# A change to a kernel

A Trainium2 kernel in raw Bass. Each change is traced through the code before it is run; then its result is given, and at the end why.

## The inputs

From the reference program:

~~~python
D_MODEL = 1024
BATCH = 1
SEQ = 512
DEPTH = 2
DEC_BATCH = 8
DEC_SEQ = 1
PAST_LEN = 2048
PAGE_SIZE = 128
EPS = 1e-6
N_SUB = 3
MACARON_W = 0.5
D_FF = 2816
HG_HEADS = 8
HG_KEY = 128
HG_VAL = 128
HG_WIDTH = HG_HEADS * HG_VAL
HG_CHUNK = 64
SSM_HEADS = 16
SSM_HEAD_DIM = 64
SSM_INNER = SSM_HEADS * SSM_HEAD_DIM
SSM_GROUPS = 4
SSM_STATE = 128
SSM_CONV = 4
SSM_CONV_CH = SSM_INNER + 2 * SSM_GROUPS * SSM_STATE
SSM_CHUNK = 64
AB_SIZES = (HG_HEADS * HG_KEY, HG_HEADS * HG_KEY, HG_WIDTH, HG_WIDTH, SSM_INNER, SSM_CONV_CH, SSM_HEADS)
AB_IN = sum(AB_SIZES)
AB_OUT = HG_WIDTH + SSM_INNER
MLA_HEADS = 16
MLA_Q_RANK = 512
MLA_KV_RANK = 256
MLA_NOPE = 128
MLA_ROPE = 64
MLA_V = 128
MLA_SCALE = (MLA_NOPE + MLA_ROPE) ** -0.5
ROPE_THETA = 10000.0
Q_BLOCK = 128
kernel_name = "hgrn2_ssd_mla_macaron_adaln_step"
F32 = jnp.float32
~~~

The reference program's inputs, by name, type and shape:

~~~text
x_prompt: float32 [1, 512, 1024]
x_sample: float32 [8, 1, 1024]
c_prompt: float32 [1, 1024]
c_sample: float32 [8, 1024]
state_hgrn: float32 [8, 8, 128, 128]
state_ssm: float32 [8, 16, 128, 64]
state_conv: float32 [8, 3, 2048]
cache_ckv: float32 [160, 128, 256]
cache_kpe: float32 [160, 128, 64]
page_table: int32 [8, 16]
ada_w: float32 [2, 1024, 9216]
ada_b: float32 [2, 9216]
norm_pre: float32 [2, 3, 1024]
norm_post: float32 [2, 3, 1024]
ffn_wg: float32 [2, 2, 1024, 2816]
ffn_wu: float32 [2, 2, 1024, 2816]
ffn_wd: float32 [2, 2, 2816, 1024]
w_in_ab: float32 [1024, 7184]
w_out_ab: float32 [2048, 1024]
hg_lb_logits: float32 [3, 1024]
hg_norm: float32 [1024]
ssm_conv_w: float32 [4, 2048]
ssm_conv_b: float32 [2048]
ssm_dt_bias: float32 [16]
ssm_a_log: float32 [16]
ssm_d: float32 [16]
ssm_norm: float32 [1024]
mla_w_dq: float32 [1024, 512]
mla_g_q: float32 [512]
mla_w_uq: float32 [512, 3072]
mla_w_dkv: float32 [1024, 320]
mla_g_kv: float32 [256]
mla_w_uk: float32 [256, 16, 128]
mla_w_uv: float32 [256, 16, 128]
mla_w_o: float32 [2048, 1024]
~~~

## The kernel

This version passes the check below. Parts that the changes do not touch are left out, as marked.

~~~python
from contextlib import ExitStack
import numpy as np
import concourse.bass as bass
from concourse import mybir
F32 = mybir.dt.float32
F32R = mybir.dt.float32r
BF16 = mybir.dt.bfloat16
I32 = mybir.dt.int32
ALU = mybir.AluOpType
ACT = mybir.ActivationFunctionType
AX_X = mybir.AxisListType.X
P = 128
D = 1024
DC = D // P
NP_ = 512
NB = 8
# ... lines 17 to 28 left out
HD = 64
MH = 16
RC = 2
ROPE = 64
PAGE = 128
NPAGE = 16
PAST = PAGE * NPAGE
QR_ = 32
QUARTERS = P // QR_
# ... lines 38 to 40 left out
PAGE_W = 4 * PAGE + 64
SCALE = float((128 + 64) ** -0.5)
NEG = -1e30
# ... lines 44 to 54 left out
def constants():
# ... lines 56 to 72 left out
    half = ROPE // 2
# ... lines 74 to 82 left out
    own = np.full((QR_, NB, NB), NEG)
# ... lines 84 to 120 left out
def build_program(nc, A, O):
    ctx = ExitStack()
    with ctx:
        def sb(name, shape, dt=F32):
# ... lines 125 to 131 left out
        def sem(name):
            return ctx.enter_context(nc.semaphore(name))
        PS = ctx.enter_context(nc.psum_tensor("PS", [P, 8, 512], F32))
# ... lines 135 to 140 left out
        Y, (HH,) = shared("sub_out", DC * T, [("hid_hi", [P, DC, T], F32R)])
        H, Y = (t[:, :].rearrange("p (a b) -> p a b", a=DC) for t in (H, Y))
# ... lines 143 to 147 left out
        W, (_, E0L, E1B, _, E1H) = shared(
            "weight_ring", 2 * WS * P,
            [("ring0", [P, 2 * DC * P], F32), ("early0_rest", [P, DC * P], BF16), ("early1_bf", [P, DC * P], BF16),
             ("ring1", [P, 2 * DC * P], F32), ("early1_hi", [P, DC * P], F32R)])
# ... lines 152 to 166 left out
        BIG, (GH_, GB, GL, MST), (_, OCH, OCB), (_, MIX_IN, _, GHB, GHL, GWL) = shared(
            "arena", 23600,
            [("gu_hi", [P, FC, T], F32R), ("gu_bf", [P, FC, T], BF16), ("gu_rest", [P, FC, T], BF16),
             ("mod_space", [P, 3 * P + 2 * DC * NSEQ], F32)],
            [("heads", [P, 2 * DC, T], F32), ("heads_hi", [P, 2 * DC, T], F32R), ("heads_bf", [P, 2 * DC, T], BF16)],
            [("hgrn_heads", [P, DC, T], F32), ("mixer_in", [P, DC, T], F32),
# ... lines 173 to 176 left out
        def const(name, rows=P):
# ... lines 178 to 182 left out
        class Arena:
            def __init__(self, t, start=0):
                self.t, self.at = t, start
            def take(self, *shape, rows=P):
                n = int(np.prod(shape))
                ap = self.t[0:rows, self.at:self.at + n]
                self.at += n
                assert self.at <= self.t.shape[1], self.at
                if len(shape) == 1:
                    return ap
                names = "abcd"[:len(shape)]
                return ap.rearrange(f"p ({' '.join(names)}) -> p {' '.join(names)}",
                                    **{k: v for k, v in zip(names, shape)})
        NORMED = Arena(BIG).take(DC, T)
        ar = Arena(MST)
# ... lines 198 to 200 left out
        ar = Arena(BIG)
        OC = ar.take(16, T)
# ... lines 203 to 223 left out
        yar = Arena(Y.rearrange("p a b -> p (a b)"))
# ... lines 225 to 231 left out
        ar = Arena(BIG, mix0)
# ... lines 233 to 267 left out
        assert ar.at <= HGRN_END
        SEG = EV[:, :, 0:NP_]
        yar = Arena(Y.rearrange("p a b -> p (a b)"))
        SM0 = yar.take(NB, GH, HD)
        CEX = yar.take(GH, NP_)
        SUU = CEX.rearrange("p a b -> p (a b)")[:, 0:2 * T].rearrange("p (a b) -> p a b", a=2)
        EAA = const("spare")[:, 0:16 * NB]
        ar = Arena(BIG, mix0)
        GQ = ar.take(4)
        GKV = ar.take(RC)
        CKV = ar.take(RC, T)
        KPE = ar.take(T)
        QL = ar.take(RC, MH, NB)
        QPS = ar.take(MH, NB, rows=ROPE)
        OL = ar.take(RC, MH, NB)
        CKVS = ar.take(RC, P, rows=NB)
        mla0 = ar.at
        CQ = Y[:, 0:4, :]
        CQH, CQB, CQL = HH[:, 4:8, :], GHB[:, 0:4, :], GHL[:, 0:4, :]
        QPE = H
        TMP = ar.take(T)
# ... lines 289 to 295 stand in the diff
        SMX = ar.take(2, 4)
        SNB = ar.take(2, 4)
        SRS = ar.take(2, 4)
# ... lines 299 to 302 left out
        def weights_of(qb):
            start = qb * (qb + 1) // 2 * P
            return PR[:, start:start + (qb + 1) * P]
        QLB = ar.take(RC, QR_)
        QPB = ar.take(2, QR_)
        PTD = ar.take(4, P)
        PTO = ar.take(QR_, rows=NB)
        DST = ar.take(10)
        ROW = ar.take(QR_ + P, rows=1)
        PD = ar.take(4, PAGE)
        PDO = ar.take(NB, rows=QR_)
        OP = ar.take(RC * P)
        WF = W[:, :, :].rearrange("p a b -> p (a b)")
        HEAD_W = 8 * P
        MLA_CONST = _COLS["neg"][1]
        war = Arena(WF, 2 * HEAD_W)
        yar = Arena(Y.rearrange("p a b -> p (a b)"))
# ... lines 320 to 329 stand in the diff
        const_in = sem("const_in")
        wait_passed = sem("wait_passed")
        w_arrived = [sem("w_arrived0"), sem("w_arrived1")]
# ... lines 333 to 439 left out
        m_cks = sem("m_cks")
        p_qc = sem("p_qc")
        p_perm = sem("p_perm")
# ... lines 443 to 452 stand in the diff
        p_pn = sem("p_pn")
        p_pt = sem("p_pt")
        p_ptc = sem("p_ptc")
        p_o = sem("p_o")
# ... lines 457 to 465 stand in the diff
        p_kv = sem("p_kv")
        p_kvc = sem("p_kvc")
        b_bc = sem("b_bc")
# ... lines 469 to 487 left out
        def pair(bank, cols=HT, rows=P):
# ... lines 489 to 491 left out
        def apart(eng):
            eng.sem_inc(wait_passed, 1)
# ... lines 494 to 497 left out
        GROUPS = {}
# ... lines 499 to 570 left out
        def _(sp):
            sp.dma_start(CT[:, :], A["const"]).then_inc(const_in, 16)
            sp.dma_start(X[:, :, :], A["x"]).then_inc(const_in, 16)
            sp.dma_start(CR, A["c"]).then_inc(const_in, 16)
            sp.dma_start(ADB[:, :, :], A["ada_b"]).then_inc(const_in, 16)
            sp.dma_start(NPRE[:, :, :], A["norm_pre"]).then_inc(const_in, 16)
            sp.dma_start(NPOST[:, :, :], A["norm_post"]).then_inc(const_in, 16)
            sp.dma_start(TABLE[:, :], A["page_table"]).then_inc(const_in, 16)
            def load(base, i, jj, tiles, src):
                slot = (base + jj) % 2
                sp.wait_ge(w_free, i * 2 + (base + jj + 1))
                sp.dma_start(W[:, slot, 0:tiles * P], src).then_inc(w_arrived[slot], 16)
# ... lines 583 to 587 left out
            def down(s, src, tiles, first):
# ... lines 589 to 591 left out
                def ada(i, jj):
                    if s < 5:
                        sp.wait_ge(mod_sums, i * 2 + ((s + 1) * 8 + jj + 1))
                        sp.dma_start(AD[:, :], A["ada_w"][i * 2 + ((s + 1) * 8 + jj)]).then_inc(ada_arrived, 16)
                if s == 1:
                    weights(0, 0)
                    weights(0, 1)
                    sp.wait_ge(part_done, ssm_group(SG_ - 1, 5) + 3)
# ... lines 600 to 612 left out
            for layer in range(2):
                ffn_up(layer * 3, layer * 2)
                down(layer * 3, A["ffn_wd"], FC, layer * 2 * DC)
                if layer == 0:
                    with sp.Fori(0, HG) as h:
                        for jj in range(2):
                            load(LOADS["hgrn"], h, jj, 16, A["w_hgrn"][h * 2 + jj])
                    with sp.Fori(0, SG_) as g:
                        for jj in range(2):
                            load(LOADS["ssm"], g, jj, 24, A["w_ssm"][g * 2 + jj])
                    down(1, A["w_out_ab"], 16, 0)
                else:
                    base = LOADS["latent"]
                    load(base, 0, 0, 16, A["mla_dq"][0])
                    load(base, 0, 1, 16, A["mla_dq"][1])
                    load(base, 0, 2, 24, A["mla_dkv"])
                    with sp.Fori(0, MH // 4) as i:
                        for jj in range(2):
                            load(LOADS["pairs"], i, jj, 24, A["mla_pairs"][i * 2 + jj])
                    base = LOADS["heads"]
                    sp.wait_ge(w_free, base + 2)
                    def head_weights(i, jj):
                        slot = (base + jj) % 2
                        sp.wait_ge(w_free, i * 2 + (base + jj + 1))
                        sp.dma_start(WF[:, slot * HEAD_W:(slot + 1) * HEAD_W],
# ... lines 638 to 647 stand in the diff
                        for jj in range(2):
                            pages_of(i, jj)
                            head_weights(i, jj + 2)
                    for jj in range(2):
                        pages_of(NB // 2 - 1, jj)
                    sp.wait_ge(k_free[0], NB // 2 + 1)
                    sp.wait_ge(w_free, LOADS["uv"] + 2)
# ... lines 655 to 660 stand in the diff
        @block.gpsimd
        def _(pool):
            pool.sem_inc(s_stored, 1)
            pool.sem_inc(st_ok, 1)
            pool.sem_inc(cv_ok, 1)
            pool.wait_ge(part_done, after_down(0))
            pool.wait_ge(acc_ready, 2)
            pool.dma_start(LB, A["lb_logits"]).then_inc(vec_in, 16)
            pool.dma_start(HVEC[:, 2, :], A["hg_norm"]).then_inc(vec_in, 16)
            pool.dma_start(CT2[:, :], A["mixer_const"]).then_inc(vec_in, 16)
            pool.dma_start(MSK[:, :, :], A["masks"]).then_inc(vec_in, 16)
            with pool.Fori(0, HG) as h:
                pool.wait_ge(h_done, h + 1)
                apart(pool)
                pool.dma_start(S0, A["state_hgrn"][h]).then_inc(s_loaded, 16)
                pool.wait_ge(h_s, h + 1)
                apart(pool)
                pool.dma_start(O["hgrn_prompt"][h], ST[:, NCH - 1, :]).then_inc(out_stored, 16)
                pool.wait_ge(s_new, h + 1)
                apart(pool)
                pool.dma_start(O["hgrn_sample"][h], S0).then_inc(out_stored, 16)
                pool.wait_ge(out_stored, h * 32 + 32)
                pool.sem_inc(s_stored, 1)
            pool.wait_ge(stage_done, 3 * HGRN_DONE)
            for dst, name in ((CW, "conv_w"), (DSK, "ssm_d"), (SNW, "ssm_norm"), (DTW, "w_dt"), (SMS[:, 0:2], "ssm_small")):
                pool.dma_start(dst, A[name]).then_inc(g_in, 16)
            pool.dma_start(STC, A["state_conv"][0]).then_inc(st_cin, 16)
            for g in range(SG_):
                pool.wait_ge(g_done, g + 1)
                pool.dma_start(SM0, A["state_ssm"][g]).then_inc(st_in, 16)
# ... lines 691 to 696 left out
                pool.sem_inc(cv_ok, 1)
                pool.wait_ge(g_conv, g * 4 + 4)
                if g + 1 < SG_:
                    pool.dma_start(STC, A["state_conv"][g + 1]).then_inc(st_cin, 16)
# ... lines 701 to 705 left out
                pool.sem_inc(st_ok, 1)
            pool.wait_ge(part_done, after_down(3))
            pool.wait_ge(acc_ready, 8)
            pool.dma_start(GQ, A["mla_gq"]).then_inc(m_cks, 16)
            pool.dma_start(GKV, A["mla_gkv"]).then_inc(m_cks, 16)
            pool.dma_start(CT2[:, MLA_CONST:], A["mixer_const"][:, MLA_CONST:]).then_inc(m_cks, 16)
            pool.wait_ge(m_norm, 4)
            pool.dma_start(O["ckv"], CKV).then_inc(out_stored, 16)
            pool.dma_start(O["kpe"], KPE[0:ROPE, :]).then_inc(out_stored, 16)
# ... lines 715 to 721 left out
        def _(pe):
            fence = fencer(pe)
            pe.sem_inc(w_free, 2)
# ... lines 725 to 937 left out
            def hgrn():
# ... lines 939 to 941 left out
                def head(h, more):
# ... lines 943 to 1033 left out
            def ssm():
# ... lines 1035 to 1039 left out
                product(0, [DTW[:, k, :] for k in range(DC)], rows_of(MIX_IN, DC), rows=16).then_inc(d_pe, 1)
# ... lines 1041 to 1053 left out
                def group_of_heads(g, more):
# ... lines 1055 to 1099 left out
                    for j in range(GH):
                        lo = (j % 2) * HD
# ... lines 1102 to 1128 left out
            def mla():
# ... lines 1130 to 1154 left out
                for c in range(3):
                    pe.wait_ge(m_copy, c + 2)
                    product(2 * (c + 1), tiles(slot, c * DC, DC), rows_of(H, DC)).then_inc(m_proj, 1)
                    if c == 0:
                        pe.wait_ge(m_copy, 4)
                        product(0, [ONES] * 4, rows_of(Y[:, 4:8, :], 4)).then_inc(m_ss, 1)
# ... lines 1161 to 1167 left out
                def queries(i, jj):
# ... lines 1169 to 1182 left out
                    for hh in range(2):
                        for r in range(RC):
                            last = pe.matmul(PS[:, 1, 3 * P + (hh * 2 + r) * NB:3 * P + (hh * 2 + r + 1) * NB],
                                             ukt[:, hh, r * P:(r + 1) * P], OC[:, i * 4 + (jj * 2 + hh), NP_:T],
                                             start=True, stop=True)
                    last.then_inc(p_ql, 1)
                def key_piece(n, hh):
                    if hh == 0:
                        w_ready(pe, LOADS["heads"], 0, n)
                    pe.wait_ge(p_kvc, 4 * n + 2 * hh)
                    for k in range(RC):
                        first = (LOADS["heads"] + n) % 2 * HEAD_W + (hh * 2 + k) * P
                        last = pe.matmul(PS[:, 4, :], WF[:, first:first + P], CKV[:, k, 0:NP_],
                                         start=(k == 0), stop=(k == RC - 1))
                    last.then_inc(p_kv, 1)
                def value_piece(n, half):
# ... lines 1199 to 1204 stand in the diff
                                             CKV[:, k, c * CH:(c + 1) * CH], uv[:, k, :],
                                             start=(k == 0), stop=(k == RC - 1))
                    last.then_inc(p_kv, 1)
# ... lines 1208 to 1221 stand in the diff
                        for qb in range(kb, 4):
                            last = pe.transpose(PS[:, kb, (qb - kb) * P:(qb - kb + 1) * P],
                                                weights_of(qb)[:, kb * P:(kb + 1) * P], IDENT)
                    last.then_inc(p_pt, 1)
                def mixed(n, hh):
                    pe.wait_ge(p_kvc, 4 * n + 4)
                    pe.wait_ge(p_ptc, n * 2 + hh + 1)
                    for kb in range(4):
                        last = pe.matmul(PS[:, 0, kb * P:NP_], VT[n % 2][:, kb, hh, :], keys_of(kb),
                                         start=(kb == 0), stop=(kb == 3))
# ... lines 1232 to 1242 stand in the diff
                                              start=(part == 0), stop=False)
                                else:
                                    half = part - RC
                                    pe.matmul(out[:, half * 64:half * 64 + 64], QPB[:, half, :],
                                              page[:, 4 * PAGE:4 * PAGE + 64], start=False, stop=(half == 1))
                    own = PS[0:QR_, 7, 256:256 + NB]
                    for r in range(RC):
                        pe.matmul(own, QLB[:, r, :], CKV[:, r, NP_:T], start=(r == 0), stop=False)
                    pe.matmul(own, QPB[0:ROPE, 0, :], KPE[0:ROPE, NP_:T], start=False, stop=True).then_inc(b_sc, 1)
# ... lines 1252 to 1270 stand in the diff
                    pe.wait_ge(b_row, n + 1)
                    pe.matmul(PS[:, 7, 392:393], ROW[:, QR_:QR_ + P], ONES[0:1, 0:1], start=True, stop=True)                        .then_inc(b_bc, 1)
                    pe.wait_ge(b_ex, n + 1)
                    for j in range(4):
                        pe.transpose(PS[:, 5, j * P:(j + 1) * P], PD[:, j, :], IDENT)
                    pe.transpose(PS[0:NB, 6, 0:QR_], PDO, IDENT[0:QR_, 0:QR_]).then_inc(b_pt, 1)
# ... lines 1277 to 1283 left out
                    if more:
                        key_piece(n + 1, 1)
# ... lines 1286 to 1291 left out
                    for r in range(RC):
# ... lines 1293 to 1295 left out
                with pe.Fori(0, MH // 4) as i:
                    for jj in range(2):
                        queries(i, jj)
# ... lines 1299 to 1304 stand in the diff
                last.then_inc(m_perm, 1)
                keep_busy(2, 10)
                for half in range(2):
                    key_piece(0, half)
                    value_piece(0, half)
# ... lines 1310 to 1314 left out
                for hh in range(8):
                    for k in range(RC):
                        last = pe.matmul(PS[:, 0, hh * NB:(hh + 1) * NB], W[:, slot, (k * 8 + hh) * P:(k * 8 + hh + 1) * P],
                                         OL[:, k, hh, :], start=(k == 0), stop=(k == RC - 1))
                last.then_inc(u_o, 1)
                pe.wait_ge(u_o, 1)
                pe.sem_inc(w_free, 1)
                slot = w_ready(pe, LOADS["uv"], 0, 1)
                for hh in range(8):
                    for k in range(RC):
                        last = pe.matmul(PS[:, 1, hh * NB:(hh + 1) * NB], W[:, slot, (k * 8 + hh) * P:(k * 8 + hh + 1) * P],
                                         OL[:, k, 8 + hh, :], start=(k == 0), stop=(k == RC - 1))
                last.then_inc(u_o, 1)
                pe.wait_ge(u_o, 2)
                pe.sem_inc(w_free, 1)
# ... lines 1330 to 1346 left out
        def _(act):
# ... lines 1348 to 1359 left out
            def pre_squares(n, hf, chunks):
                for c in chunks:
                    if n:
                        act.wait_ge(x_ready, piece(n - 1, hf, c))
                    act.activation(Y[:, c, side(hf)], X[:, c, side(hf)], ACT.Square).then_inc(pre_sq, 1)
# ... lines 1365 to 1370 left out
            def normed(n, hf, c):
                cols = prompt_half(hf)
# ... lines 1373 to 1382 left out
                if n == 1:
                    act.drain()
                    act.activation(GHB[:, c, side(hf)], dst[:, c, side(hf)], ACT.Copy).then_inc(bf_ready, 1)
            def cut_parts(src, hi, bf):
                act.activation(hi, src, ACT.Copy).then_inc(w_hi_ready, 1)
                act.activation(bf, src, ACT.Copy).then_inc(w_bf_ready, 1)
# ... lines 1389 to 1458 left out
            def down(s):
                stage, mixer = ("down", s), s % 3 == 1
                base, loads, _ = GROUPS[stage]
# ... lines 1462 to 1504 left out
                if mixer:
                    for c in range(2 * DC):
                        if c % DC == 0:
                            cut(0, 0, c // DC)
                        if c % 2:
                            act.activation(OCH[:, c, :], OC[:, c, :], ACT.Copy).then_inc(oc_hi, 1)
                        act.activation(OCB[:, c, :], OC[:, c, :], ACT.Copy).then_inc(oc_bf, 1)
# ... lines 1512 to 1526 left out
            def hgrn():
# ... lines 1528 to 1548 left out
                def head(h, more):
# ... lines 1550 to 1561 left out
                    act.activation(two(VF), pair(6), ACT.Copy).then_inc(h_vf, 1)
# ... lines 1563 to 1565 left out
                    act.activation(VV.rearrange("p a b -> p (a b)"), PS[:, 6, :], ACT.Copy).then_inc(h_v, 1)
# ... lines 1567 to 1575 left out
                    act.activation(KDT.rearrange("p a b -> p (a b)"), PS[:, 4, :], ACT.Copy).then_inc(h_kdt, 1)
# ... lines 1577 to 1593 left out
            def ssm():
# ... lines 1595 to 1609 left out
                act.sem_inc(g_r, 1)
                def raw(g, c, ahead=0):
                    act.wait_ge(part_done, ssm_group(g, c) + (6 * ahead + 3))
                    act.activation(two(XR[:, c, :]), pair(XBANK[c]), ACT.Copy).then_inc(g_raw, 1)
                act.wait_ge(cv_ok, 1)
                raw(0, 0)
                def group_of_heads(g, more):
# ... lines 1617 to 1627 left out
                    act.activation(BTK.rearrange("p a b -> p (a b)"), PS[:, 6, :], ACT.Copy).then_inc(g_btk, 1)
# ... lines 1629 to 1635 left out
                    for j in range(GH):
                        act.wait_ge(g_seg, g * 4 + (j + 1))
                        act.activation(SEG[:, j, :], SEG[:, j, :], ACT.Exp).then_inc(g_sege, 1)
                        if j == 1:
                            projected(g, 5)
                            act.activation(two(GZ[:, 1, :]), pair(ZBANK[1]), ACT.Copy).then_inc(g_zraw, 1)
# ... lines 1642 to 1661 left out
            def mla():
# ... lines 1663 to 1668 left out
                for c in range(4):
                    act.wait_ge(m_proj, c + 1)
                    if c % 2:
                        act.sem_inc(w_free, 1)
                    act.activation(two(CQ[:, c, :]), pair(2 * c), ACT.Copy)
                    act.activation(two(Y[:, 4 + c, :]), pair(2 * c), ACT.Square).then_inc(m_copy, 1)
# ... lines 1675 to 1687 left out
                def queries(i, jj, more):
                    n = i * 2 + jj
                    for c in range(3):
# ... lines 1691 to 1694 left out
                        act.activation(two(dst), pair(QBANK[c]), ACT.Copy).then_inc(p_qc, 1)
# ... lines 1696 to 1703 left out
                for c in range(4):
                    last = act.activation(CQB[:, c, :], CQ[:, c, :], ACT.Copy)
                last.then_inc(m_copy, 1)
                act.wait_ge(m_proj, 7)
                act.sem_inc(w_free, 1)
                act.activation(two(QR), pair(6), ACT.Copy).then_inc(m_copy, 1)
                act.wait_ge(m_ss, 2)
                inv_rms(m_root, RC * P)
                act.wait_ge(m_norm, 4)
                with act.Fori(0, MH // 4 - 1) as i:
                    for jj in range(2):
                        queries(i, jj, True)
                for jj in range(2):
                    queries(MH // 4 - 1, jj, jj == 0)
# ... lines 1718 to 1724 stand in the diff
                        act.sem_inc(w_free, 1)
                    act.activation(VT[jj % 2][:, 2 * half:2 * half + 2].rearrange("p a b c -> p (a b c)"), PS[:, 4, :],
                                   ACT.Copy).then_inc(p_kvc, 1)
                def exponentials(i, jj, hh):
                    for at, qb in enumerate((3, 2, 1, 0)):
                        act.wait_ge(p_mx, i * 16 + (jj * 8 + hh * 4 + at + 1))
                        act.activation(weights_of(qb), PS[:, qb, 0:(qb + 1) * P], ACT.Exp,
                                       bias=SNB[:, hh, qb:qb + 1], scale=SCALE,
                                       accum_out=SRS[:, hh, qb:qb + 1]).then_inc(p_pr, 1)
                def transposed(i, jj, hh):
                    act.wait_ge(p_pt, i * 4 + (jj * 2 + hh + 1))
                    for kb in range(4):
                        last = act.activation(keys_of(kb), PS[:, kb, 0:NP_ - kb * P], ACT.Copy)
# ... lines 1738 to 1747 stand in the diff
                                   scale=SCALE, accum_out=DST[:, 4:5])
                    act.activation(PDO, PDO, ACT.Exp, bias=DST[0:QR_, 3:4], scale=SCALE,
                                   accum_out=DST[0:QR_, 5:6])
                    act.drain().then_inc(b_ex, 1)
                    if more:
                        key_piece(i, jj + 1, 0)
                    mixed(i, jj, 0)
                    act.wait_ge(b_pt, n + 1)
                    act.activation(PTD.rearrange("p a b -> p (a b)"), PS[:, 5, :], ACT.Copy)
                    act.activation(PTO, PS[0:NB, 6, 0:QR_], ACT.Copy).then_inc(b_ptc, 1)
                    act.wait_ge(b_all, n + 1)
                    act.activation(DST[:, 9:10], DST[:, 2:3], ACT.Exp, bias=DST[:, 8:9], scale=SCALE).then_inc(b_w, 1)
# ... lines 1760 to 1771 stand in the diff
                    key_piece(0, 0, half)
                    value_piece(0, 0, half)
                with act.Fori(0, MH // 4 - 1) as i:
# ... lines 1775 to 1780 left out
                for n in range(2):
                    act.activation(OC[:, 8 * n:8 * n + 8, NP_:T],
                                   PS[:, n, 0:8 * NB].rearrange("p (a b) -> p a b", a=8), ACT.Copy)
# ... lines 1784 to 1804 left out
        def _(dve):
            fence = fencer(dve)
            tt, ts, stt = dve.tensor_tensor, dve.tensor_scalar, dve.scalar_tensor_tensor
            dve.sem_inc(mod_sums, 1)
            dve.sem_inc(gu_taken, 2)
            dve.sem_inc(y_taken, 2)
            dve.sem_inc(part_done, 2)
            dve.sem_inc(p_oc, 2)
            dve.sem_inc(p_qc, 3)
            dve.sem_inc(p_qp, 1)
            dve.sem_inc(p_qlt, 1)
            dve.sem_inc(h_done, 1)
            dve.sem_inc(h_ptk, 2)
            def bcast(ap, axis, n):
                ap = ap.unsqueeze(axis)
                shape = list(ap.shape)
                shape[axis] = n
                return ap.to_broadcast(shape)
            def mod_copy(s, i, jj):
                dve.wait_ge(mod_sums, i * 2 + (s * 8 + jj + 2))
                if s == 0:
                    dve.sem_inc(w_free, 1)
# ... lines 1827 to 1845 left out
            def add_half(s, hf):
# ... lines 1847 to 1849 left out
                if hf:
                    dve.sem_inc(y_taken, 1)
            def cut_of(stage):
                base = LOADS[stage]
                def cut(i, jj, j):
# ... lines 1855 to 1858 left out
                    tt(WL_[:, buf, 0:n], W[:, slot, j * DC * P:j * DC * P + n], WH[:, buf, 0:n].bitcast(F32),
                       ALU.subtract).then_inc(w_rest_ready, 1)
                    if j == per_load(stage) - 1:
                        dve.drain()
                        dve.wait_ge(w_bf_ready, g + 1)
                        dve.sem_inc(w_free, 1)
# ... lines 1865 to 1875 left out
            def pre_norm(n, hf):
                ffn = n % 3 != 1
                dst = NORMED if ffn else MIX_IN if n == 1 else H
                cols, past = prompt_half(hf), slice(NP_, T)
# ... lines 1880 to 1895 left out
                def scaled(c):
# ... lines 1897 to 1899 left out
                    else:
                        tt(dst[:, c, cols], X[:, c, cols], R[:, cols], ALU.mult).then_inc(xr_ready, 1)
                scaled(0)
                scaled(1)
                for c in range(DC):
                    if n != 4:
                        dve.wait_ge(hid_ready, piece(n, hf, c))
                    if ffn:
                        stt(HL[:, c, cols], dst[:, c, cols], MOD[:, c, 0:1], HH[:, c, cols].bitcast(F32), ALU.add,
                            ALU.subtract).then_inc(rest_ready, 1)
# ... lines 1910 to 1916 left out
            def post_norm(s, hf):
                past = slice(NP_, T)
                cols = prompt_half(hf)
# ... lines 1920 to 1924 left out
                for c in range(0, DC, 2):
# ... lines 1926 to 1928 left out
                    for cc in range(c, c + 2):
                        tt(X[:, cc, side(hf)], X[:, cc, side(hf)], Y[:, cc, side(hf)], ALU.add).then_inc(x_ready, 1)
            def cut_rest(g, src, rest, hi):
                dve.wait_ge(w_hi_ready, g + 1)
                tt(rest, src, hi.bitcast(F32), ALU.subtract).then_inc(w_rest_ready, 1)
            def cut_pair(s, n):
# ... lines 1935 to 1943 left out
                dve.sem_inc(w_free, 1)
            def ffn_up(s, f):
                cut, cut_next = cut_of(("up", s)), cut_of(("down", s))
                def finish(i, jj):
# ... lines 1948 to 1955 left out
                    tt(GL[:, n, :], gu, GH_[:, n, :].bitcast(F32), ALU.subtract).then_inc(gu_ready, 1)
# ... lines 1957 to 1980 left out
            def down(s):
# ... lines 1982 to 1994 left out
                def tail():
# ... lines 1996 to 1998 left out
                    if groups == 3:
# ... lines 2000 to 2003 left out
                        dve.sem_inc(w_free, 1)
# ... lines 2005 to 2014 left out
                if s % 3 == 1:
                    for c in range(2 * DC):
# ... lines 2017 to 2023 left out
                        tt(OCL[:, c, :], OC[:, c, :], OCH[:, c, :].bitcast(F32), ALU.subtract).then_inc(oc_rest, 1)
# ... lines 2025 to 2034 left out
            def ssm_cut(g, c, ahead=0):
# ... lines 2036 to 2038 left out
                if c % 3 == 2:
                    dve.drain()
                    dve.wait_ge(w_bf_ready, ssm_group(g, c) + (6 * ahead + 1))
                    dve.sem_inc(w_free, 1)
            def hgrn_cut(h, c, ahead=0):
# ... lines 2044 to 2046 left out
                if c in (QUERY, GATE):
                    dve.drain()
                    dve.wait_ge(w_bf_ready, hgrn_group(h, c) + (4 * ahead + 1))
                    dve.sem_inc(w_free, 1)
            def hgrn():
# ... lines 2052 to 2066 left out
                tt(LB, LB, bcast(LMX, 1, 3), ALU.subtract).then_inc(lb_exp, 1)
# ... lines 2068 to 2093 left out
                def head(h, more):
# ... lines 2095 to 2097 left out
                    tt(KD.rearrange("p (a b) -> p a b", b=CH), B4[:, :, CH - 1:CH].to_broadcast([P, NCH, CH]), B4,
                       ALU.subtract).then_inc(h_d, 1)
                    for n, m in enumerate(LEVELS):
# ... lines 2101 to 2104 left out
                        tt(d[:, :, 0, :], ref, b[:, :, 0, :], ALU.subtract).then_inc(h_d, 1)
# ... lines 2106 to 2131 left out
                    for n in range(1 + len(LEVELS)):
# ... lines 2133 to 2142 left out
                        if n == 0:
                            tt(AB, src, bcast(const("fold")[:, 0:QR_], 1, NCH), ALU.mult).then_inc(h_ptk, 1)
# ... lines 2145 to 2181 left out
            def ssm():
# ... lines 2183 to 2214 left out
                dve.sem_inc(g_done, 1)
# ... lines 2216 to 2329 left out
            def mla():
# ... lines 2331 to 2344 left out
                def pair_of_heads(i, jj, more):
# ... lines 2346 to 2350 left out
                    rotate(QPE[:, n, :], 4).then_inc(p_qp, 1)
# ... lines 2352 to 2361 left out
                    dve.sem_inc(w_free, 1)
# ... lines 2363 to 2375 left out
                rotate(KPE, 4).then_inc(m_norm, 1)
# ... lines 2377 to 2385 left out
                def row_max(n, hh, qb):
                    dve.wait_ge(p_sc, n * 8 + (hh * 4 + 4 - qb))
# ... lines 2388 to 2392 left out
                    ts(SNB[:, hh, qb:qb + 1], SMX[:, hh, qb:qb + 1], -SCALE, None, ALU.mult).then_inc(p_mx, 1)
                def normalise(n, hh, qb):
                    p = weights_of(qb)
                    dve.wait_ge(p_pr, n * 8 + (hh * 4 + 4 - qb))
                    dve.reciprocal(SRI[:, hh, qb:qb + 1], SRS[:, hh, qb:qb + 1])
                    dve.drain()
                    ts(p, p, SRI[:, hh, qb:qb + 1], None, ALU.mult).then_inc(p_pn, 1)
# ... lines 2400 to 2405 left out
                def queries(b):
                    dve.tensor_copy(QLB[:, :, 0:MH], QL[:, :, :, b])
                    dve.tensor_copy(QPB[0:ROPE, 0, 0:MH], QPS[:, :, b])
                    dve.tensor_copy(QPB[ROPE:P, 1, 0:MH], QPS[:, :, b])
                    dve.drain().then_inc(b_q, 1)
                def own_max(b):
                    dve.wait_ge(b_sc, b + 1)
                    tt(PDO, PS[0:QR_, 7, 256:256 + NB], const("own", QR_)[:, bass.ds(b * NB, NB)], ALU.add)
                    dve.reduce_max(DST[:, 0:1], PS[:, 6, :], AX_X)
                    dve.drain()
                    dve.reduce_max(DST[0:QR_, 1:2], PDO, AX_X)
# ... lines 2417 to 2421 left out
                def common_max(b):
                    dve.wait_ge(b_mt, b + 1)
                    dve.reduce_max(ROW[:, 0:QR_], PS[0:1, 7, 264:264 + P].rearrange("p (a b) -> p b a", a=QUARTERS), AX_X)
                    dve.drain()
                    ts(ROW[:, QR_:QR_ + P].rearrange("p (a b) -> p a b", a=QUARTERS),
# ... lines 2427 to 2438 stand in the diff
                    tt(DST[:, 7:8], DST[:, 7:8], DST[:, 9:10], ALU.mult)
                    dve.drain()
                    dve.wait_ge(b_o, b + 1)
# ... lines 2442 to 2459 stand in the diff
                for jj in range(2):
                    step(MH // 4 - 1, jj, jj == 0)
                fence()
# ... lines 2463 to 2558 left out
def kernel(**inputs):
# ... lines 2560 to 2564 left out
    A = {n: nc.dram_tensor(f"in_{n}", a.shape, _mybir.dt.from_np(a.dtype), kind="ExternalInput").ap()
# ... lines 2566 to 2573 left out
    def rows(a):
# ... lines 2575 to 2584 left out
~~~

## The check

Each version is built for the chip and then run in the instruction-level simulator with its race detector on. The run must end, and the outputs must be finite and agree with the reference within bounds. A version can fail by a data race, a semaphore race, a deadlock, NaN or inf, wrong values, a read of memory that it has not written, or a refusal by the build. The simulator fills memory that was never written with NaN and refuses most reads of bytes that still belong to an earlier tile.

## Change 1, to the kernel above

~~~diff
--- before.py
+++ after.py
@@ -289,7 +289,7 @@
         QR = ar.take(T)
         SQL = ar.take(2, T)
         ar = Arena(BIG, mla0)
-        KN = ar.take(2, NP_)
+        KNB, KNL = (ar.take(NP_).bitcast(BF16).rearrange("p (a b) -> p a b", a=2) for _ in range(2))
         VT = [ar.take(NCH, 2, P) for _ in range(2)]
         PR = ar.take(10 * P)
         PTR = ar.take(10 * P)
@@ -320,10 +320,16 @@
         aar = Arena(AD)
         car = Arena(PARTS)
         mar = Arena(PARTS, _WIDTH[1])
-        PAGES = [[yar.take(PAGE_W) for _ in range(7)] + [war.take(PAGE_W) for _ in range(7)]
-                 + [ar.take(PAGE_W) for _ in range(2)],
-                 [aar.take(PAGE_W) for _ in range(5)] + [car.take(PAGE_W) for _ in range(6)] + [mar.take(PAGE_W)]
-                 + [ar.take(PAGE_W) for _ in range(4)]]
+        EARLY_PAGES = [[war.take(PAGE_W) for _ in range(7)] + [ar.take(PAGE_W)],
+                       [car.take(PAGE_W) for _ in range(6)] + [mar.take(PAGE_W), ar.take(PAGE_W)]]
+        LATE_PAGES = [aar.take(PAGE_W) for _ in range(5)] + [ar.take(PAGE_W) for _ in range(3)]
+        def page_at(jj, quarter, q):
+            return (EARLY_PAGES[jj] if quarter < 2 else LATE_PAGES)[2 * q + quarter % 2]
+        har = Arena(HH.rearrange("p a b -> p (a b)"))
+        KNH, QNH, QPH, KPH = har.take(2, NP_), har.take(NP_), har.take(NP_), har.take(NP_)
+        yar = Arena(Y.rearrange("p a b -> p (a b)"), har.at)
+        QNB, QNL, KPS2 = (yar.take(NP_ // 2).bitcast(BF16) for _ in range(3))
+        QPS2 = yar.take(NP_).bitcast(BF16).rearrange("p (a b) -> p a b", a=2)
         assert car.at <= MLA_CONST
         TABLE = sb("page_table", [1, NB * NPAGE], I32)
         stage_done = sem("stage_done")
@@ -443,10 +449,6 @@
         p_qp = sem("p_qp")
         p_ql = sem("p_ql")
         p_qlt = sem("p_qlt")
-        p_v = sem("p_v")
-        p_vc = sem("p_vc")
-        p_k = sem("p_k")
-        p_kc = sem("p_kc")
         p_sc = sem("p_sc")
         p_mx = sem("p_mx")
         p_pr = sem("p_pr")
@@ -457,9 +459,15 @@
         p_oc = sem("p_oc")
         k_in = [sem("k_in0"), sem("k_in1")]
         k_free = [sem("k_free0"), sem("k_free1")]
+        k_late_in = sem("k_late_in")
+        k_late_free = sem("k_late_free")
+        key_hi = sem("key_hi")
+        key_rest_done = sem("key_rest_done")
+        rope_key_hi = sem("rope_key_hi")
+        query_hi = sem("query_hi")
+        query_rest_done = sem("query_rest_done")
         b_q = sem("b_q")
         b_sc = sem("b_sc")
-        b_mx = sem("b_mx")
         b_ex = sem("b_ex")
         b_m = sem("b_m")
         b_mt = sem("b_mt")
@@ -638,10 +646,15 @@
                                      A["mla_pairs"][i * 2 + jj][:, 12 * P:20 * P]).then_inc(w_arrived[slot], 16)
                     def pages_of(i, jj):
                         sp.wait_ge(k_free[jj], i + 1)
-                        for pg in range(NPAGE):
-                            page = sp.value_load(TABLE[0:1, bass.ds(i * (2 * NPAGE) + (jj * NPAGE + pg), 1)],
-                                                 min_val=0, max_val=A["pages"].shape[0] - 1)
-                            sp.dma_start(PAGES[jj][pg], A["pages"][page]).then_inc(k_in[jj], 16)
+                        for quarter in range(4):
+                            if quarter == 2:
+                                sp.wait_ge(k_late_free, i * 2 + (jj + 1))
+                            for q in range(QUARTERS):
+                                pg = 4 * q + quarter
+                                page = sp.value_load(TABLE[0:1, bass.ds(i * (2 * NPAGE) + (jj * NPAGE + pg), 1)],
+                                                     min_val=0, max_val=A["pages"].shape[0] - 1)
+                                sp.dma_start(page_at(jj, quarter, q), A["pages"][page])\
+                                  .then_inc(k_in[jj] if quarter < 2 else k_late_in, 16)
                     head_weights(0, 0)
                     head_weights(0, 1)
                     with sp.Fori(0, NB // 2 - 1) as i:
@@ -655,6 +668,7 @@
                     load(LOADS["uv"], 0, 0, 16, A["mla_uv"][0])
                     load(LOADS["uv"], 0, 1, 16, A["mla_uv"][1])
                     sp.wait_ge(k_free[1], NB // 2 + 1)
+                    sp.wait_ge(k_late_free, NB + 1)
                     down(4, A["mla_wo"], 16, 0)
                 ffn_up(layer * 3 + 2, layer * 2 + 1)
                 down(layer * 3 + 2, A["ffn_wd"], FC, (layer * 2 + 1) * DC)
@@ -1199,6 +1213,7 @@
                     slot = (LOADS["heads"] + n) % 2
                     uv = WF[:, slot * HEAD_W + 4 * P:(slot + 1) * HEAD_W].rearrange("p (a b) -> p a b", a=2)
                     pe.wait_ge(p_kvc, 4 * n + 2 * half + 1)
+                    pe.wait_ge(key_rest_done, 2 * n + half + 1)
                     for c in (2 * half, 2 * half + 1):
                         for k in range(RC):
                             last = pe.matmul(PS[:, 4, (c % 2) * 256:(c % 2 + 1) * 256],
@@ -1208,14 +1223,19 @@
                 def scores(n, hh):
                     lo = hh * ROPE
                     pe.wait_ge(p_kvc, 4 * n + 2 * hh + 1)
+                    pe.wait_ge(key_rest_done, 2 * n + hh + 1)
+                    pe.wait_ge(query_hi, 3 * n + hh + 2)
+                    pe.wait_ge(query_rest_done, 3 * n + hh + 2)
                     for qb in (3, 2, 1, 0):
                         if qb == 0:
                             pe.wait_ge(p_oc, n * 2 + hh + 2)
-                        pe.matmul(PS[:, qb, 0:(qb + 1) * P], OC[:, 2 * n + hh, qb * P:(qb + 1) * P],
-                                  KN[:, hh, 0:(qb + 1) * P], start=True, stop=False)
-                    for qb in (3, 2, 1, 0):
-                        pe.matmul(PS[:, qb, 0:(qb + 1) * P], QPE[lo:lo + ROPE, n, qb * P:(qb + 1) * P],
-                                  KPE[lo:lo + ROPE, 0:(qb + 1) * P], start=False, stop=True).then_inc(p_sc, 1)
+                        rows, cols = slice(qb * P, (qb + 1) * P), slice(0, (qb + 1) * P)
+                        out = PS[:, qb, cols]
+                        pe.matmul(out, QNH[:, rows], KNH[:, hh, cols], start=True, stop=False)
+                        pe.matmul(out, QPH[lo:lo + ROPE, rows], KPH[lo:lo + ROPE, cols], start=False, stop=False)
+                        pe.matmul(out, QNB[:, rows], KNL[:, hh, cols], start=False, stop=False)
+                        pe.matmul(out, QNL[:, rows], KNB[:, hh, cols], start=False, stop=False)
+                        pe.matmul(out, QPS2[:, hh, rows], KPS2[:, cols], start=False, stop=True).then_inc(p_sc, 1)
                 def transposes(n, hh):
                     pe.wait_ge(p_pn, n * 8 + hh * 4 + 4)
                     for kb in range(4):
@@ -1232,11 +1252,13 @@
                     last.then_inc(p_o, 1)
                 def page_scores(i, jj):
                     pe.wait_ge(b_q, i * 2 + (jj + 1))
-                    pe.wait_ge(k_in[jj], i * (16 * NPAGE) + 16 * NPAGE)
+                    pe.wait_ge(k_in[jj], i * (8 * NPAGE) + 8 * NPAGE)
                     for quarter in range(4):
+                        if quarter == 2:
+                            pe.wait_ge(k_late_in, (i * 2 + (jj + 1)) * (8 * NPAGE))
                         for part in range(4):
                             for q in range(QUARTERS):
-                                page = PAGES[jj][4 * q + quarter]
+                                page = page_at(jj, quarter, q)
                                 out = PS[q * QR_:(q + 1) * QR_, 6, quarter * PAGE:(quarter + 1) * PAGE]
                                 if part < RC:
                                     pe.matmul(out, QLB[:, part, :], page[:, part * PAGE:(part + 1) * PAGE],
@@ -1252,19 +1274,21 @@
                 def page_mix(i, jj):
                     pe.wait_ge(b_ptc, i * 2 + (jj + 1))
                     pe.wait_ge(b_all, i * 2 + (jj + 1))
-                    for j in range(4):
+                    for j in (2, 3, 0, 1):
                         for q in range(QUARTERS):
-                            pe.matmul(PS[q * QR_:(q + 1) * QR_, 7, 0:RC * P], PTD[:, j, q * QR_:(q + 1) * QR_],
-                                      PAGES[jj][4 * q + j][:, 2 * PAGE:4 * PAGE], start=(j == 0),
-                                      stop=(j == 3 and q > 0))
+                            last = pe.matmul(PS[q * QR_:(q + 1) * QR_, 7, 0:RC * P], PTD[:, j, q * QR_:(q + 1) * QR_],
+                                             page_at(jj, j, q)[:, 2 * PAGE:4 * PAGE], start=(j == 2),
+                                             stop=(j == 1 and q > 0))
+                        if j == 3:
+                            last.then_inc(k_late_free, 1)
                     pe.matmul(PS[0:QR_, 7, 0:RC * P], PTO, CKVS.rearrange("p a b -> p (a b)"),
                               start=False, stop=True).then_inc(b_o, 1)
                 def step(n, more):
                     scores(n, 0)
                     page_scores(n // 2, n % 2)
+                    if more:
+                        key_piece(n + 1, 0)
                     transposes(n, 0)
-                    if more:
-                        key_piece(n + 1, 0)
                     pe.wait_ge(b_m, n + 1)
                     pe.matmul(PS[0:1, 7, 264:264 + P], DST[:, 2:3], IDENT, start=True, stop=True).then_inc(b_mt, 1)
                     mixed(n, 0)
@@ -1299,6 +1323,7 @@
                 fence()
                 for bb in range(2):
                     pe.sem_inc(k_free[bb], 1)
+                pe.sem_inc(k_late_free, 1)
                 keep_busy(2, 8)
                 for r in range(RC):
                     last = pe.transpose(PS[0:NB, 5, r * P:(r + 1) * P], CKV[:, r, NP_:T], IDENT)
@@ -1718,7 +1743,17 @@
                 fence()
                 def key_piece(i, jj, hh):
                     act.wait_ge(p_kv, i * 8 + (4 * jj + 2 * hh + 1))
-                    act.activation(KN[:, hh, :], PS[:, 4, :], ACT.Copy).then_inc(p_kvc, 1)
+                    act.activation(KNH[:, hh, :], PS[:, 4, :], ACT.Copy).then_inc(key_hi, 1)
+                    act.activation(KNB[:, hh, :], PS[:, 4, :], ACT.Copy).then_inc(p_kvc, 1)
+                def query_parts(i, head):
+                    q = OC[:, i * 4 + head, 0:NP_]
+                    act.activation(QNB, q, ACT.Copy)
+                    act.activation(QNH, q, ACT.Copy).then_inc(query_hi, 1)
+                def rope_parts(i, jj):
+                    q = QPE[:, i * 2 + jj, 0:NP_]
+                    for hh in range(2):
+                        act.activation(QPS2[0:ROPE, hh, :], q[hh * ROPE:(hh + 1) * ROPE, :], ACT.Copy)
+                    act.activation(QPH, q, ACT.Copy).then_inc(query_hi, 1)
                 def value_piece(i, jj, half):
                     act.wait_ge(p_kv, i * 8 + (4 * jj + 2 * half + 2))
                     if half:
@@ -1738,10 +1773,12 @@
                     last.then_inc(p_ptc, 1)
                 def mixed(i, jj, hh):
                     act.wait_ge(p_o, i * 4 + (jj * 2 + hh + 1))
+                    apart(act)
                     act.activation(OC[:, i * 4 + (jj * 2 + hh), 0:NP_], PS[:, 0, :], ACT.Copy).then_inc(p_oc, 1)
                 def step(i, jj, more):
                     n = i * 2 + jj
                     exponentials(i, jj, 0)
+                    query_parts(i, 2 * jj + 1)
                     transposed(i, jj, 0)
                     act.wait_ge(b_m, n + 1)
                     act.activation(PD.rearrange("p a b -> p (a b)"), PS[:, 6, :], ACT.Exp, bias=DST[:, 3:4],
@@ -1760,12 +1797,18 @@
                     exponentials(i, jj, 1)
                     if more:
                         value_piece(i, jj + 1, 0)
+                        query_parts(i, 2 * jj + 2)
                     transposed(i, jj, 1)
                     if more:
                         key_piece(i, jj + 1, 1)
+                        rope_parts(i, jj + 1)
                     mixed(i, jj, 1)
                     if more:
                         value_piece(i, jj + 1, 1)
+                act.activation(KPS2[ROPE:P, :], KPE[ROPE:P, 0:NP_], ACT.Copy)
+                act.activation(KPH, KPE[:, 0:NP_], ACT.Copy).then_inc(rope_key_hi, 1)
+                query_parts(0, 0)
+                rope_parts(0, 0)
                 act.wait_ge(m_perm, 2)
                 act.activation(CKVS.rearrange("p a b -> p (a b)"), PS[0:NB, 5, 0:RC * P], ACT.Copy)
                 for half in range(2):
@@ -2427,12 +2470,25 @@
                        bcast(ROW[:, 0:QR_], 1, QUARTERS), -SCALE, None, ALU.mult).then_inc(b_row, 1)
                     dve.wait_ge(b_bc, b + 1)
                     dve.tensor_copy(DST[:, 8:9], PS[:, 7, 392:393]).then_inc(b_all, 1)
-                def combine(b, jj):
+                def key_rest(i, jj, hh):
+                    dve.wait_ge(key_hi, i * 4 + (2 * jj + hh + 1))
+                    tt(KNL[:, hh, :], PS[:, 4, :], KNH[:, hh, :].bitcast(F32), ALU.subtract).then_inc(key_rest_done, 1)
+                def query_rest(i, jj, hh):
+                    dve.wait_ge(query_hi, i * 6 + (3 * jj + 2 * hh + 1))
+                    tt(QNL, OC[:, i * 4 + (2 * jj + hh), 0:NP_], QNH.bitcast(F32), ALU.subtract).then_inc(query_rest_done, 1)
+                def rope_rest(i, jj):
+                    dve.wait_ge(query_hi, i * 6 + (3 * jj + 2))
+                    for hh in range(2):
+                        own = slice(hh * ROPE, (hh + 1) * ROPE)
+                        last = tt(QPS2[ROPE:P, hh, :], QPE[own, i * 2 + jj, 0:NP_], QPH[own, :].bitcast(F32), ALU.subtract)
+                    last.then_inc(query_rest_done, 1)
+                def page_sum(b):
                     dve.wait_ge(b_ex, b + 1)
                     tt(DST[:, 6:7], DST[:, 4:5], DST[:, 5:6], ALU.add)
                     dve.drain()
                     dve.wait_ge(b_w, b + 1)
                     tt(DST[:, 6:7], DST[:, 6:7], DST[:, 9:10], ALU.mult).then_inc(b_sum, 1)
+                def combine(b, jj):
                     dve.wait_ge(b_tot, b + 1)
                     dve.reciprocal(DST[:, 7:8], PS[:, 7, 393:394])
                     dve.drain()
@@ -2442,18 +2498,35 @@
                     dve.sem_inc(k_free[jj], 1)
                     ts(OP, PS[:, 7, 0:RC * P], DST[:, 7:8], None, ALU.mult)
                     dve.drain().then_inc(b_on, 1)
+                def page_out(b):
                     dve.wait_ge(b_oc, b + 1)
                     dve.tensor_copy(OL[:, :, :, b], PS[:, 7, 432:432 + RC * MH].rearrange("p (a b) -> p a b", a=RC))
                 def step(i, jj, more):
                     n = i * 2 + jj
                     softmax(n, 0)
                     own_max(n)
+                    query_rest(i, jj, 1)
                     common_max(n)
+                    if more:
+                        key_rest(i, jj + 1, 0)
                     softmax(n, 1)
+                    page_sum(n)
+                    if more:
+                        query_rest(i, jj + 1, 0)
+                        key_rest(i, jj + 1, 1)
                     combine(n, jj)
+                    if more:
+                        rope_rest(i, jj + 1)
+                    page_out(n)
                     if more:
                         queries(n + 1)
                 queries(0)
+                dve.wait_ge(rope_key_hi, 1)
+                tt(KPS2[0:ROPE, :], KPE[0:ROPE, 0:NP_], KPH[0:ROPE, :].bitcast(F32), ALU.subtract)
+                query_rest(0, 0, 0)
+                rope_rest(0, 0)
+                for hh in range(2):
+                    key_rest(0, 0, hh)
                 with dve.Fori(0, MH // 4 - 1) as i:
                     for jj in range(2):
                         step(i, jj, True)
~~~

### Trace

1. Hunks in order.
- Arena: `KN` (1024 fp32 words) becomes bf16 `KNB`, `KNL`, 512 words each.
- Pages: `EARLY_PAGES[jj]` (8 each), one shared `LATE_PAGES` (8); `KNH, QNH, QPH, KPH` in float32r `HH`; `QNB, QNL, KPS2, QPS2` in `Y` after `har.at`.
- Semaphores: `p_v, p_vc, p_k, p_kc, b_mx` go; `k_late_*`, `key_hi`, `key_rest_done`, `rope_key_hi`, `query_hi`, `query_rest_done` come.
- SP: page loads split early/late; final wait on `k_late_free`.
- PE: new waits; five matmuls per score bank 0-3; `page_mix` order 2,3,0,1 in bank 7; `key_piece(n + 1, 0)` moved ahead of `transposes`.
- ACT: hi and bf16 copies of keys (bank 4), queries, rope parts; `apart` in `mixed`.
- DVE: remainder subtractions; `combine` split into `page_sum`, `combine`, `page_out`.

2. Space. `har.at` = 1024+3·512 = 2560; `yar` adds 768+512, ending at 3840, under `DC*T` (4096 or more). `ar` takes 1+1+3 = 5 pages against 6 before; `war` 7, `car` 6, `mar` 1, `aar` 5 as before. Everything fits. `HH` and `Y` come from one `shared` call, and the offset keeps the two sets disjoint if the layouts coincide; `shared` is left out.

3. Late pages. `k_late_free`: PE adds 1 after the fence, then 1 per step at `j == 3`. SP waits for n+1 before late pages of step n: n=0 needs 1, n=4 needs 5 (mix of step 3 done), n=7 needs 8. The final value is 9 = `NB + 1`. `k_late_in` gains 8·16 = 128 = `8 * NPAGE` per step; PE waits (n+1)·128, and the next eight cannot be issued until PE's own mix of step n, so only step n's loads meet the count. `k_in[jj]` at (i+1)·128 is gated by `k_free[jj]` likewise. SP issues `head_weights(i, jj + 2)` after `pages_of(i, jj)`: weights n+2 follow mix n-1, while PE in step n needs only weights n+1. No cycle arises. In `page_mix`, `start=(j == 2)` marks the first matmul of each quadrant, and `j` pairs `PTD[:, j]` with `page_at(jj, j, q)`, the same page 4q+j as in `page_scores`.

4. Query counts. `query_hi`: prologue 1 (head 0), 2 (rope 0); step n adds head 2n+1 (3n+3), head 2n+2 (3n+4), rope n+1 (3n+5). DVE waits 3n+2hh+1 and 3n+2, PE waits 3n+hh+2: n=0 gives 2 and 3, n=7 gives 23 and 24, the last increment being 24. DVE's `query_rest_done` runs in the same order. ACT rewrites `QNH/QNB` after `exponentials`, which waits on `p_mx`, itself behind `p_sc` of all four banks; those scores waited for `query_rest_done`. The single buffers are covered by that chain.

5. Score arithmetic. hi·hi, bf(q)·rest(k), rest(q)·bf(k). `QPS2` holds bf(q) on 0:64 and rest(q) on 64:128; `KPS2` holds rest(k) on 0:64 and bf(k) on 64:128, so the cross terms pair correctly. `KPE[ROPE:P]` was read by the old hh=1 matmul, so it is written. `start=True` is on the first matmul of each bank only. In `rope_rest` both SBUF inputs use slice `own` and start on the same partition.

6. Bank 4 against PE. `value_piece(n, half)` now waits `key_rest_done >= 2n+half+1`, so it follows DVE's read; it also waits `p_kvc >= 4n+2half+1`, ACT's `KNB` copy. PE's overwrite is closed on both readers.

7. Bank 4 between ACT and DVE. ACT's `key_piece` issues `activation(KNH[:, hh, :], PS[:, 4, :])` with `.then_inc(key_hi, 1)`, then `activation(KNB[:, hh, :], PS[:, 4, :])` with `.then_inc(p_kvc, 1)`. DVE's `key_rest` waits `key_hi >= 4i+2jj+hh+1` and then runs `tt(KNL[:, hh, :], PS[:, 4, :], ...)`. Is this read kept apart from ACT's second read? `key_hi` rises when the first copy ends, the moment the second starts. DVE does not wait on `p_kvc`, and ACT does not wait on `key_rest_done`. Both read all 512 columns on all 128 partitions, so the same bank and quadrants. The Trainium skill, "PSUM — Partial Sum Buffer", states that two engines on one bank and quadrant at once raise a collision, ScalarE read with VectorE read included, and that colliding readers mostly get wrong data.

8. First trip by hand. DVE's prologue does the `KPS2` subtraction, `query_rest(0, 0, 0)`, `rope_rest(0, 0)`, then waits `key_hi >= 1`. ACT reaches `key_piece(0, 0, 0)` only after `m_perm >= 2` and `p_kv >= 1`, so DVE is probably already parked on the wait. The `KNH` copy ends, `key_hi` = 1, and ACT's `KNB` copy and DVE's `tt` start on bank 4 together. The same pair returns for hh=1 (`key_hi` = 2) and for every n up to `key_hi` = 16. No printed line separates them on any trip. Whether the simulator counts two reads as a conflict, the Trainium skill does not say.

9. Writes over `Y`/`HH`. ACT's prologue writes `KPH`, `QNH`, `QPH`, `QNB`, `QPS2` after its `fence()`. PE read `CQH = HH[:, 4:8, :]` (words from 4T, overlapping `KPH`) in `queries`; ACT's last `p_qc` copies wait on those products, in lines left out. ACT reads `KPE` behind `m_norm >= 4` and `QPE[:, 0]`; its wait on DVE's `p_qp` lies in omitted lines and `fencer`.

10. `OC`. DVE's `query_rest(i, jj, 1)` reads `OC[:, 2n+1]`; ACT's `mixed` overwrites it after `p_o`, which follows `scores(n, 1)` and its `query_rest_done` wait. Closed by that wait.

11. Moved and reordered work. `key_piece(n + 1, 0)` on PE waits `p_kvc >= 4(n+1)`, ACT's last value copy of the previous step (4 after the prologue), available before `transposes`. ACT overwrites `KNH[:, 0]` after `p_kv`, a matmul that ends after `scores(n, 0)` since matmuls complete in program order. DVE's `key_rest(i, jj + 1, 0)` follows `common_max`, needing `b_bc`; ACT's `key_piece` needs `b_m` and `p_kv`, both earlier. `key_rest(i, jj + 1, 1)` sits before `combine`; PE lines 1277-1291 are left out, so a cycle there cannot be traced, and none shows in the printed part.

12. Weighing. Counts, page slots, space and arithmetic close. The one open fault is step 7: ScalarE and VectorE on PSUM bank 4 with no order between them, present on every schedule and met in the prologue before the first scores. The doubt is whether the detector reports a read-read pair. The forecast is a PSUM bank conflict, a data race.

Verdict before the run: it fails with a data race (chance of passing: 24 in 100).

### Result

The version failed with a data race.

~~~text
PsumBankConflict: PSUM bank conflict (core 0): DVE READ(PS) and the earlier Activation READ(PS) both use PSUM bank 4, partitions 0-31, and nothing orders them: the earlier instruction is Activation instruction #1366 and engine DVE is only synchronized with Activation instructions through #1365.
Prior Instruction I-16135 : ACT Activation out=[dt.bfloat16@arena_set+21564:[[47200, 128], [1, 512]]] in=[dt.float32@PS_set+2048:[[4096, 128], [1, 512]], 0, 1, 0] func=ActivationFunctionType.Copy  update:S[p_kvc]++1
Current Instruction I-19646 : DVE TensorTensor wait:S[key_hi]>=1 out=[dt.bfloat16@arena_set+22588:[[47200, 128], [1, 512]]] in=[dt.float32@PS_set+2048:[[4096, 128], [1, 512]], dt.float32@hid_hi_set:[[4160, 128], [1, 512]]] op=AluOpType.subtract  update:S[key_rest_done]++1
~~~

## Trying a fix

Step 7 found this: I-16135 is the `KNB` copy (`p_kvc`), I-19646 is `key_rest` in DVE's prologue; `key_hi` orders only through #1365, the `KNH` copy. Exchanging the copies makes `key_hi` cover both bank-4 reads, as `query_hi` already does in `query_parts`.

~~~diff
--- before.py
+++ after.py
@@ -1744,6 +1744,6 @@
                 def key_piece(i, jj, hh):
                     act.wait_ge(p_kv, i * 8 + (4 * jj + 2 * hh + 1))
+                    act.activation(KNB[:, hh, :], PS[:, 4, :], ACT.Copy).then_inc(p_kvc, 1)
                     act.activation(KNH[:, hh, :], PS[:, 4, :], ACT.Copy).then_inc(key_hi, 1)
-                    act.activation(KNB[:, hh, :], PS[:, 4, :], ACT.Copy).then_inc(p_kvc, 1)
                 def query_parts(i, head):
                     q = OC[:, i * 4 + head, 0:NP_]
~~~

`key_hi` now follows both ACT reads, so DVE's subtraction starts after them. `p_kvc` rises before `KNH` is written, but `value_piece` and `scores` also wait on `key_rest_done`, which follows `key_hi`. Counts and space stay the same, and no cycle is added. The remaining risk is a second fault in the left-out PE lines or the `Y`/`HH` overlap; a pass is more likely than not. Chance of passing: 77 in 100.

The patched version passed the check.

The run confirms that `key_hi`, raised by the later copy, orders both ACT reads of bank 4 before DVE's subtraction, and that the moved `p_kvc` breaks nothing in the simulator; the patched version was not run on a chip. This cures the fault. It gives up only the unsafe overlap of the second copy with the subtraction and keeps the whole change. The likeness to `query_parts` is only in the order of the copies: `query_parts` and `rope_parts` read SBUF, not PSUM, so the bank rule does not touch them.

## Why change 1 failed

Two engines on one PSUM bank and quadrant need an order, reads included; the rule is the simulator's, and the Trainium skill, "PSUM — Partial Sum Buffer", agrees, so a chip would be harmed when the reads overlap (not run). Before the change ACT's single `KN` copy was the only printed read of a key product in bank 4, and PE's `p_kvc` wait followed it.

The trace in hindsight. Step 7 decided it by finding that `key_hi` rises between ACT's two reads, and step 8 placed the first meeting at `key_hi` = 1; both hold. The message settles the doubt of steps 8 and 12: the simulator counts two unordered reads as a conflict. Step 11's range is loose, since lines 1284-1285 are printed. Steps 2, 9 and 11 rested on left-out lines (`shared`, `fencer`, part of PE's `step`); the patched version leaves those places unchanged and ran without race or deadlock in the simulator. Step 8's "probably already parked" was a guess at timing; the message objects to the missing order alone. The trace named no second fault, and the run showed none.

To carry over. When a change adds an access from a second engine to a PSUM bank and quadrant, check that each access by the other engine there is ordered before or after it. A wait that counts an earlier access does not cover a later one, and two reads from ScalarE and VectorE need the order too.
